# A change to a kernel

A Trainium2 kernel in Tile for eight cores. Each change is traced through the code before it is run; then its result is given, and at the end why.

## The inputs

From the reference program:

~~~python
D_MODEL = 1024
BATCH = 1
SEQ = 512
DEPTH = 1
GLA_HEADS = 4
GLA_DK = D_MODEL // 8
GLA_DV = D_MODEL // 4
GLA_GATE_RANK = 16
GLA_TAU = 16.0
GLA_CHUNK = 64
GLA_K_WIDTH = GLA_HEADS * GLA_DK
GLA_V_WIDTH = GLA_HEADS * GLA_DV
ATT_GROUPS = ((128, 1), (512, 4), (2048, 16))
ATT_HEADS_PER_GROUP = 8
ATT_HEAD_DIM = 64
ATT_BLOCK = 128
ROT_DIM = ATT_HEAD_DIM // 4
ROPE_THETA = 500000.0
ATT_QKV_WIDTH = len(ATT_GROUPS) * ATT_HEADS_PER_GROUP * ATT_HEAD_DIM
ATT_OUT_WIDTH = ATT_HEADS_PER_GROUP * ATT_HEAD_DIM
IN_SPLIT_SIZES = (GLA_K_WIDTH, GLA_K_WIDTH, GLA_V_WIDTH, GLA_V_WIDTH, GLA_GATE_RANK,
                  ATT_QKV_WIDTH, ATT_QKV_WIDTH, ATT_QKV_WIDTH, D_MODEL, D_MODEL)
IN_WIDTH = sum(IN_SPLIT_SIZES)
N_EXPERTS = 32
TOP_K = 4
EXPERT_FF = D_MODEL
SWIGLU_LIMIT = 7.0
SWIGLU_ALPHA = 1.702
MOE_BLOCK = 128
EPS = 1e-5
kernel_name = 'hybrid_gla_dilated_attn_moe'
_drawn_inputs = setup_float32
def setup_float32(seed: int = 0) -> dict:
    key = jax.random.key(0)
    ks = jax.random.split(key, 17)
    def nrm(k, shape, scale):
        return jax.random.normal(k, shape, jnp.float32) * scale
    return {
        'x': nrm(ks[0], (BATCH, SEQ, D_MODEL), 1.0),
        'norm_mix_g': 1.0 + nrm(ks[1], (DEPTH, D_MODEL), 0.02),
        'w_in': nrm(ks[2], (DEPTH, D_MODEL, IN_WIDTH), D_MODEL ** -0.5),
        'gla_gate_up': nrm(ks[3], (DEPTH, GLA_GATE_RANK, GLA_K_WIDTH), GLA_GATE_RANK ** -0.5),
        'gla_gate_bias': nrm(ks[4], (DEPTH, GLA_K_WIDTH), 0.1),
        'gla_norm_g': 1.0 + nrm(ks[5], (DEPTH, GLA_DV), 0.02),
        'w_branch_gla': nrm(ks[6], (DEPTH, GLA_V_WIDTH, D_MODEL), GLA_V_WIDTH ** -0.5),
        'w_branch_att': nrm(ks[7], (DEPTH, ATT_OUT_WIDTH, D_MODEL), ATT_OUT_WIDTH ** -0.5),
        'w_mix_out': nrm(ks[8], (DEPTH, D_MODEL, D_MODEL), D_MODEL ** -0.5),
        'norm_ffn_g': 1.0 + nrm(ks[9], (DEPTH, D_MODEL), 0.02),
        'router_w': nrm(ks[10], (DEPTH, D_MODEL, N_EXPERTS), D_MODEL ** -0.5),
        'router_b': nrm(ks[11], (DEPTH, N_EXPERTS), 0.01),
        'expert_w_gate_up': nrm(ks[12], (DEPTH, N_EXPERTS, D_MODEL, 2 * EXPERT_FF), D_MODEL ** -0.5),
        'expert_b_gate_up': nrm(ks[13], (DEPTH, N_EXPERTS, 2 * EXPERT_FF), 0.01),
        'expert_w_down': nrm(ks[14], (DEPTH, N_EXPERTS, EXPERT_FF, D_MODEL), EXPERT_FF ** -0.5),
        'expert_b_down': nrm(ks[15], (DEPTH, N_EXPERTS, D_MODEL), 0.01),
        'norm_final_g': 1.0 + nrm(ks[16], (D_MODEL,), 0.02),
    }
def setup_float32(seed=0):
    import zlib
    import numpy as np
    out = dict(_drawn_inputs(seed))
    spreads = {}
    factors = {'expert_b_gate_up': 8.0, 'expert_b_down': 8.0, 'norm_final_g': 2.859}
    for name, (base, spread) in spreads.items():
        noise = np.random.default_rng([zlib.crc32(name.encode()), seed]).standard_normal(out[name].shape)
        drawn = base * np.exp(spread * noise) if base else spread * noise
        out[name] = jnp.asarray(drawn.astype(out[name].dtype))
    for name, factor in factors.items():
        out[name] = (out[name] * factor).astype(out[name].dtype)
    return out
def setup_inputs():
    return {k: jnp.asarray(v).astype(jnp.bfloat16) for k, v in setup_float32(0).items()}
~~~

## The kernel

This version passes the check below.

~~~python
import numpy as np
import ml_dtypes
from concourse import mybir
import concourse.bass as bass
BF = mybir.dt.bfloat16
F32 = mybir.dt.float32
FH = mybir.dt.float16
A = mybir.AluOpType
AF = mybir.ActivationFunctionType
RG = [list(range(8))]
EPS = 1e-5
CAP = 96
ALLC = ("core_a", "core_b", "hbm")
def input_shard_spec():
    return {
        "gla_gate_up": (None, None, ("core_a", "core_b")),
        "gla_gate_bias": (None, ("core_a", "core_b")),
        "gla_norm_g": (None, "hbm"),
        "w_branch_gla": (None, None, ALLC),
        "w_branch_att": (None, None, ALLC),
        "w_mix_out": (None, ALLC, None),
        "expert_w_gate_up": (None, ALLC, None, None),
        "expert_b_gate_up": (None, ALLC, None),
        "expert_w_down": (None, ALLC, None, None),
    }
def _tables():
    bf = ml_dtypes.bfloat16
    ident = np.eye(128, dtype=np.float32)
    ii = np.arange(128)
    NEG = -1e30
    q, k = ii[:, None], ii[None, :]
    g0 = np.concatenate([np.where(k >= q, 0.0, NEG), np.where(k <= q, 0.0, NEG)], 1)
    def dil(d):
        off = np.where((q - k) % d == 0, 0.0, NEG)
        dg = np.where(((q - k) % d == 0) & (k <= q), 0.0, NEG)
        return np.concatenate([off, off, off, dg], 1)
    masks = np.concatenate([g0, dil(4), dil(16)], 1)
    j, i = ii[:, None], ii[None, :]
    glam = ((j // 64 == i // 64) & (j <= i)).astype(np.float32)
    ustrict = (j < i).astype(np.float32)
    rot = np.zeros((128, 128), np.float32)
    for h in range(2):
        for m in range(8):
            rot[h * 64 + m + 8, h * 64 + m] = 1
            rot[h * 64 + m, h * 64 + m + 8] = 1
    cb = np.concatenate([rot, glam, ustrict, masks], 1).astype(bf)
    ident = ident.astype(bf)
    inv = 500000.0 ** (-np.arange(8, dtype=np.float32) * (2.0 / 16))
    ang = (np.arange(512, dtype=np.float32)[:, None] * inv[None, :]).astype(np.float32)
    c, s = np.cos(ang).T, np.sin(ang).T
    C = np.ones((64, 512), np.float32)
    S = np.zeros((64, 512), np.float32)
    C[0:8] = c
    C[8:16] = c
    S[0:8] = -s
    S[8:16] = s
    ct = np.tile(C, (2, 1)).astype(np.float16)
    st = np.tile(S, (2, 1)).astype(np.float32)
    return ident, cb, ct, st
def kernel(tc, ins, outs):
    nc = tc.nc
    out = outs[0]
    id_np, cb_np, ct_np, st_np = _tables()
    id_d = nc.inline_tensor(id_np, name="id_tab")
    cb_d = nc.inline_tensor(cb_np, name="cb_tab")
    ct_d = nc.inline_tensor(ct_np, name="ct_tab")
    st_d = nc.inline_tensor(st_np, name="st_tab")
    pid = nc.sync.partition_id()
    hid = pid // 2
    oth = nc.s_assert_within(pid + 1 - 2 * (pid - 2 * hid), 0, 7)
    w_in = ins["w_in"]
    def dma(o, i):
        return nc.sync.dma_start(out=o, in_=i)
    def tt(o, a, b, op, eng=None):
        return (eng or nc.vector).tensor_tensor(out=o, in0=a, in1=b, op=op)
    def ts(o, i, s1, op0, s2=None, op1=None, eng=None):
        kw = {} if op1 is None else dict(op1=op1)
        return (eng or nc.vector).tensor_scalar(out=o, in0=i, scalar1=s1, scalar2=s2, op0=op0, **kw)
    def stt(o, a, s, b, op0, op1, **kw):
        return nc.vector.scalar_tensor_tensor(out=o, in0=a, scalar=s, in1=b, op0=op0, op1=op1, **kw)
    def act(o, i, f, **kw):
        return nc.scalar.activation(out=o, in_=i, func=f, **kw)
    def mm(o, l, r, st, sp, **kw):
        return nc.tensor.matmul(o, lhsT=l, rhs=r, start=st, stop=sp, **kw)
    def exch(out_, in_, **kw):
        with tc.collective(replica_groups=RG, shared_outs=[out_], sems=1) as cc:
            (s,) = cc.sems
            inc = cc.remote_dma_broadcast_einops(out_, in_, remote_sem=s, **kw)
            return cc.wait_inc(s, inc, acquire=[out_]).ins
    import contextlib
    es = contextlib.ExitStack()
    with es:
        cst = es.enter_context(tc.sbuf_pool(name="cst", bufs=1))
        wp = es.enter_context(tc.sbuf_pool(name="wp", bufs=3))
        pe_cm = tc.sbuf_pool(name="pe", bufs=1)
        pe = pe_cm.__enter__()
        psa = es.enter_context(tc.psum_pool(name="psa", bufs=4))
        pool = [psa]
        def ps(shape=(128, 512), dt=F32):
            return pool[0].tile(list(shape), dt, tag="ps", name="ps")
        def bank(tag, bufs, esz):
            n = 2048 if tag == "t2" else {"b8": 8192, "b4": 4096, "t1": 1024}[tag]
            def f(shape, dt, name):
                return cst.tile(shape, dt, tag=tag, bufs=bufs, name=name)
            return f
        b8 = bank("b8", 2, 0)
        b4 = bank("b4", 4, 0)
        t2 = bank("t2", 5, 0)
        t1 = bank("t1", 3, 0)
        ones = cst.tile([128, 128], BF, name="ones")
        nc.vector.memset(ones[:], 1.0)
        xT = pe.tile([128, 8, 512], FH, name="xT")
        rmask = pe.tile([128, 512], BF, name="rmask")
        nc.vector.memset(rmask[:], 1.0)
        nc.vector.memset(rmask[:].rearrange("p (c i) -> p c i", i=64)[:, :, 0:1], 0.0)
        def warm(rhs, n):
            p = ps()
            for i in range(n):
                mm(p[:, 0:rhs.shape[-1]], ones[:], rhs, True, True)
        ident = cst.tile([128, 128], BF, name="ident")
        dma(ident[:], id_d[:])
        x_sb = pe.tile([128, 4, 1024], BF, name="x_sb", offset=0)
        for b in range(4):
            dma(x_sb[:, b, :], ins["x"][0, b * 128:(b + 1) * 128, :])
        vr = pe.tile([26, 128], BF, name="vr")
        dma(vr[0:8, :], ins["norm_mix_g"][0].rearrange("(k p) -> k p", p=128))
        dma(vr[8:16, :], ins["norm_ffn_g"][0].rearrange("(k p) -> k p", p=128))
        dma(vr[16:24, :], ins["norm_final_g"].rearrange("(k p) -> k p", p=128))
        dma(vr[24:25, :], ins["gla_gate_bias"][0:1, :])
        dma(vr[25:26, :], ins["gla_norm_g"][0:1, :])
        c128 = pid * 128
        c64 = pid * 64
        def wload(dst, off, n):
            dma(dst, w_in[0, :, bass.ds(off, n)].rearrange("(k p) n -> p k n", p=128))
        R1 = 16384
        wV = pe.tile([128, 8, 464], BF, name="wV", offset=R1)
        wA = [pe.tile([128, 8, 128], BF, name="wA%d" % i, offset=R1 + 7424 + 2048 * i) for i in range(8)]
        R2 = R1 + 7424 + 16384
        wload(wA[0][:, :, 0:64], c64 + 3088, 64)
        wload(wA[0][:, :, 64:128], c64 + 3600, 64)
        wload(wV[:, :, 448:464], 3072, 16)
        wload(wV[:, :, 192:320], c128 + 1024, 128)
        wload(wV[:, :, 320:448], oth * 128 + 1024, 128)
        for g in range(3):
            wload(wV[:, :, g * 64:(g + 1) * 64], c64 + (6160 + g * 512), 64)
        wload(wA[1][:, :, 0:64], c64 + 4624, 64)
        wload(wA[1][:, :, 64:128], c64 + 5136, 64)
        cb = cst.tile([128, 128], BF, name="ustr")
        rg = pe.tile([128, 256], BF, name="rg")
        dma(rg[:], cb_d[:, 0:256])
        rot, glam = rg[:, 0:128], rg[:, 128:256]
        ct = pe.tile([128, 512], FH, name="ct", offset=R2 + 2048)
        dma(ct[:], ct_d[:])
        st = pe.tile([128, 512], F32, name="st", offset=R2)
        dma(st[:], st_d[:])
        wload(wA[2][:, :, 0:64], c64 + 4112, 64)
        wload(wA[2][:, :, 64:128], c64 + 5648, 64)
        gup = pe.tile([16, 128], BF, name="gup")
        dma(gup[:], ins["gla_gate_up"][0])
        wload(wA[3][:], hid * 128, 128)
        wload(wA[4][:], hid * 128 + 512, 128)
        masks = pe.tile([128, 1280], BF, name="masks")
        dma(masks[:], cb_d[:, 384:384 + 1280])
        mslice = lambda g, n: masks[:, {0: 256, 1: 768, 2: 1280}[g] - n:{0: 256, 1: 768, 2: 1280}[g]]
        wload(wA[5][:], c128 + 2048, 128)
        wload(wA[6][:], c128 + 7696, 128)
        wload(wA[7][:], c128 + 8720, 128)
        xo = pe.tile([64, 1024], BF, name="xo")
        dma(xo[:], ins["x"][0, bass.ds(c64, 64), :])
        wbg = t2([128, 8, 128], BF, "wbg")
        dma(wbg[:], ins["w_branch_gla"][0].rearrange("(s p) n -> p s n", p=128))
        wba = t2([64, 8, 128], BF, "wba")
        dma(wba[:], ins["w_branch_att"][0].rearrange("(s p) n -> p s n", p=64))
        wmix = t2([128, 1024], BF, "wmix")
        dma(wmix[:], ins["w_mix_out"][0])
        ustr = cb
        dma(ustr[:], cb_d[:, 256:384])
        rw_b = cst.tile([128, 8, 32], BF, name="rw_b")
        dma(rw_b[:], ins["router_w"][0].rearrange("(k p) n -> p k n", p=128))
        rb_b = cst.tile([64, 32], BF, name="rb_b")
        dma(rb_b[:], ins["router_b"][0:1, :].broadcast_to([64, 32]))
        bdn = cst.tile([32, 1024], BF, name="bdn")
        dma(bdn[:], ins["expert_b_down"][0])
        br = pe.tile([32, 256], BF, name="br")
        dma(br[:], ins["expert_b_gate_up"][0].rearrange("e (t n) -> (e t) n", n=256))
        def wsrc(e, i):
            return ins["expert_w_gate_up"][0, e, :, i * 1024:(i + 1) * 1024] if i < 2 else ins["expert_w_down"][0, e]
        def wtile(pool_, e, i, gate=None):
            t = pool_.tile([128, 8, 1024], BF, tag="w", name="w")
            src = wsrc(e, i)
            for q in range(4):
                if gate is not None:
                    with tc.issue_after(gate):
                        nc.gpsimd.tensor_copy(t[0:1, 2 * q, 0:1], ident[0:1, 0:1])
                dma(t[:, 2 * q:2 * q + 2], src[q * 256:(q + 1) * 256].rearrange("(k p) n -> p k n", p=128))
            return t
        wt = {}
        order = [(e, i) for e in range(4) for i in range(3)]
        for e, i in order[:3]:
            wt[e, i] = wtile(wp, e, i)
        identh = cst.tile([128, 128], FH, name="identh")
        mh1 = cst.tile([128, 1], F32, name="mh1")
        nc.vector.memset(mh1[:], -0.5)
        epst = cst.tile([128, 1], F32, name="epst")
        nc.vector.memset(epst[:], EPS)
        nc.scalar.preload_act_table_set("natural_log_exp_and_others")
        ssq = cst.tile([128, 4], F32, name="ssq")
        rss, xss, pts = [], [None] * 4, [None] * 4
        def x_sq(b):
            junk = pe.tile([128, 1024], BF, name="junk%d" % b, offset=12288 + 2048 * (b % 2))
            if b == 0:
                stt(junk[:], x_sb[:, b, :], 1.0, x_sb[:, b, :], A.mult, A.mult, accum_out=ssq[:, b:b + 1])
            else:
                act(junk[:], x_sb[:, b, :], AF.Square, accum_out=ssq[:, b:b + 1])
        def x_ts(b):
            rs = cst.tile([128, 1], F32, name="rs", bufs=4)
            ts(rs[:], ssq[:, b:b + 1], 1.0 / 1024, A.mult, EPS, A.add)
            nc.gpsimd.tensor_tensor(out=rs[:], in0=rs[:], in1=mh1[:], op=A.pow)
            rss.append(rs)
        def x_xs(b):
            xs = pe.tile([128, 1024], FH, name="xs%d" % b, offset=8192 + 2048 * (b % 2))
            ts(xs[:], x_sb[:, b, :], rss[b][:, 0:1], A.mult)
            p = ps(shape=(128, 1024), dt=FH)
            for k in range(8):
                nc.tensor.transpose(p[:, k * 128:(k + 1) * 128], xs[:, k * 128:(k + 1) * 128], identh[:])
            pts[b] = p
        def x_ev(b):
            pv = pts[b][:].rearrange("p (k j) -> p k j", k=8)
            tt(xT[:, 0:5, b * 128:(b + 1) * 128], pv[:, 0:5, :], gmix[:, 0:5].unsqueeze(2).broadcast_to([128, 5, 128]), A.mult)
            for k in range(5, 8):
                act(xT[:, k, b * 128:(b + 1) * 128], pv[:, k, :], AF.Copy, scale=gmix[:, k:k + 1])
        ET = mybir.EngineType
        with tc.manual_schedule(engines={ET.PE, ET.DVE, ET.Activation}):
            warm(rmask[:], 14)
            nc.vector.tensor_copy(identh[:], ident[:])
            for b in range(4):
                x_sq(b)
            p = ps(dt=BF)
            nc.tensor.transpose(p[:, 0:26], vr[:], ident[0:26, 0:26])
            vec = cst.tile([128, 26], F32, name="vec")
            gmix, gffn, gfin, gbias, gng = vec[:, 0:8], vec[:, 8:16], vec[:, 16:24], vec[:, 24:25], vec[:, 25:26]
            x_ts(0)
            x_ts(1)
            x_xs(0)
            nc.vector.tensor_copy(vec[:], p[:, 0:26])
            warm(rmask[:], 2)
            x_xs(1)
            x_ts(2)
            x_ev(0)
            warm(rmask[:], 2)
            x_xs(2)
            x_ts(3)
            x_ev(1)
            warm(rmask[:], 3)
            x_xs(3)
            x_ev(2)
            warm(rmask[:], 4)
            x_ev(3)
        def proj(t):
            p = ps()
            for k in range(8):
                mm(p[:], wA[t][:, k, :], xT[:, k, :], k == 0, k == 7)
            return p
        roped = [None] * 3
        lows = [None] * 3
        def rope_tile(t):
            p = proj(t)
            raw = pe.tile([128, 512], FH, name="raw%d" % t, offset=R2 + 3072 + 1024 * (t % 2))
            nc.scalar.copy(raw[:], p[:])
            p2 = ps()
            mm(p2[:], rot, raw[:], True, True)
            o = pe.tile([128, 512], FH, name="ro%d" % t)
            ta = pe.tile([128, 512], FH, name="ta")
            tt(o[:], raw[:], ct[:], A.mult, eng=nc.gpsimd)
            tt(ta[:], p2[:], st[:], A.mult)
            tt(o[:], o[:], ta[:], A.add)
            lo = pe.tile([64, 512], FH, name="lo%d" % t)
            nc.scalar.copy(lo[:], o[64:128, :])
            roped[t], lows[t] = o, lo
        rope_tile(0)
        avt = pe.tile([128, 4, 192], FH, name="avt")
        gvt = pe.tile([128, 4, 256], FH, name="gvt")
        glt = pe.tile([128, 4, 16], FH, name="glt")
        for b in range(4):
            p = ps()
            for k in range(8):
                mm(p[:, 0:464], xT[:, k, b * 128:(b + 1) * 128], wV[:, k, :], k == 0, k == 7)
            nc.vector.tensor_copy(glt[:, b, :], p[:, 448:464])
            nc.scalar.copy(avt[:, b, :], p[:, 0:192])
            nc.scalar.copy(gvt[:, b, :], p[:, 192:448])
        p = ps(dt=FH)
        for b in range(4):
            nc.tensor.transpose(p[0:16, b * 128:(b + 1) * 128], glt[:, b, :], identh[:])
        glrT = pe.tile([16, 512], FH, name="glrT", offset=12288)
        nc.vector.tensor_copy(glrT[:], p[0:16, :])
        zp = ps()
        mm(zp[:], gup[:], glrT[:], True, True)
        s32 = lambda name, i: pe.tile([128, 512], F32, name=name, offset=2048 * i)
        za, zm, bcs, e1, e2 = s32("za", 0), s32("zm", 1), s32("bcs", 2), s32("e1", 3), s32("e2", 4)
        act(za[:], zp[:], AF.Abs, bias=gbias)
        act(za[:], za[:], AF.Exp, scale=-1.0)
        act(za[:], za[:], AF.Ln, bias=1.0)
        ts(zm[:], zp[:], gbias, A.add, 0.0, A.min)
        tt(zm[:], zm[:], za[:], A.subtract)
        nc.vector.tensor_tensor_scan(out=bcs[:], data0=rmask[:], data1=zm[:], initial=0.0, op0=A.mult, op1=A.add)
        lnb = cst.tile([128, 1], F32, name="lnb")
        nc.vector.memset(lnb[:], float(np.log(128.0 ** -0.5)))
        dec = pe.tile([128, 8], F32, name="dec")
        act(e2[:], bcs[:], AF.Exp, scale=-1.0 / 16)
        act(dec[:], bcs[:].rearrange("p (c i) -> p c i", i=64)[:, :, 63], AF.Exp, scale=1.0 / 16)
        act(e1[:], bcs[:], AF.Exp, scale=1.0 / 16, bias=lnb[:, 0:1])
        rope_tile(1)
        rope_tile(2)
        qT = [roped[0][0:64, :], lows[0][:], roped[2][0:64, :]]
        kT = [roped[1][0:64, :], lows[1][:], lows[2][:]]
        qe = pe.tile([128, 512], BF, name="qe")
        ke = pe.tile([128, 512], BF, name="ke")
        kd = pe.tile([128, 512], BF, name="kd")
        ysa = t1([64, 512], FH, "ysa")
        oh = []
        def gla_k():
            p = proj(4)
            tt(ke[:], p[:], e2[:], A.mult)
            tt(kd[:].rearrange("p (c i) -> p c i", i=64), ke[:].rearrange("p (c i) -> p c i", i=64),
               dec[:].unsqueeze(2).broadcast_to([128, 8, 64]), A.mult)
            p = proj(3)
            tt(qe[:], p[:], e1[:], A.mult)
        def gla_state():
            p = ps(dt=BF)
            for b in range(4):
                nc.tensor.transpose(p[:, b * 128:(b + 1) * 128], kd[:, b * 128:(b + 1) * 128], ident[:])
            kdt = pe.tile([128, 4, 128], BF, name="kdt")
            nc.scalar.copy(kdt[:].rearrange("p b n -> p (b n)"), p[:])
            atp = ps()
            for b in range(4):
                s = slice(b * 128, (b + 1) * 128)
                mm(atp[:, s], ke[:, s], qe[:, s], True, True)
            at = pe.tile([128, 512], BF, name="at")
            tt(at[:].rearrange("p (b i) -> p b i", b=4), atp[:].rearrange("p (b i) -> p b i", b=4),
               glam.unsqueeze(1).broadcast_to([128, 4, 128]), A.mult)
            sprev = None
            up = [None, None]
            stb = pe.tile([128, 7, 256], BF, name="stb", offset=12288)
            for n in range(7):
                h0 = (n % 2) * 64
                if n % 4 < 2:
                    up[n % 2] = ps()
                pn = up[n % 2][:, (n % 4) // 2 * 256:(n % 4) // 2 * 256 + 256]
                mm(pn, kdt[h0:h0 + 64, n // 2, :], gvt[h0:h0 + 64, n // 2, :], True, True)
                stf = pe.tile([128, 256], F32, name="stf", bufs=2)
                if n == 0:
                    nc.vector.tensor_copy(stf[:], pn)
                else:
                    stt(stf[:], sprev[:], dec[:, n:n + 1], pn, A.mult, A.add)
                sprev = stf
                nc.gpsimd.tensor_copy(stb[:, n, :], stf[:])
            for half in range(2):
                p = ps()
                vs = slice(half * 128, half * 128 + 128)
                for b in range(4):
                    mm(p[:, b * 128:(b + 1) * 128], gvt[:, b, vs], at[:, b * 128:(b + 1) * 128], True, False, skip_group_check=True)
                    for n in (2 * b, 2 * b + 1):
                        if n > 0:
                            mm(p[:, n * 64:(n + 1) * 64], stb[:, n - 1, vs], qe[:, n * 64:(n + 1) * 64], False, n == 2 * b + 1, skip_group_check=True)
                oh.append(p)
        def sigm(o, z, tmp):
            ts(tmp, z, -80.0, A.max)
            act(tmp, tmp, AF.Exp, scale=-1.0)
            act(tmp, tmp, AF.Ln, bias=1.0)
            act(o, tmp, AF.Exp, scale=-1.0)
        s32b = lambda name: pe.tile([128, 512], F32, name=name, offset={"gz": R1 + 7424 + 6144, "gs": R1 + 7424 + 8192, "rsd": R2, "gt": R2 + 3072}[name])
        gs, gz = s32b("gs"), s32b("gz")
        def gla_gr():
            p = proj(5)
            ts(gz[:], p[:], gng, A.mult)
            sigm(gs[:], p[:], gs[:])
            tt(gz[:], gz[:], gs[:], A.mult)
        def gla_out():
            ssp = ps()
            for half in (1, 0):
                sq = pe.tile([128, 512], BF, name="sq%d" % half, offset=R1 + 5120 + 1024 * half)
                act(sq[:], oh[half][:], AF.Square)
                mm(ssp[:], ones[:], sq[:], half == 1, half == 0)
            rsd = s32b("rsd")
            act(rsd[:], ssp[:], AF.Ln, scale=1.0 / 256, bias=epst[:, 0:1])
            act(rsd[:], rsd[:], AF.Exp, scale=-0.5)
            tt(gz[:], gz[:], oh[0][:], A.mult)
            ysg = pe.tile([128, 512], FH, name="ysg")
            tt(ysg[:], gz[:], rsd[:], A.mult)
            yg_all = b8([128, 8, 512], FH, "yg_all")
            exch(yg_all[:], ysg[:], repeat="R p f -> S p R f")
            return yg_all
        def att(qb):
            nks = [min(qb + 1, 2), qb + 1, qb + 1]
            nblk = sum(nks)
            tot = nblk * 128
            parts = [[0, 1], [2]] if nblk > 8 else [[0, 1, 2]]
            mx = pe.tile([128, 8], F32, name="mx", bufs=2)
            pr = pe.tile([128, 1280], FH, name="pr%d" % qb, offset=R1 + 2560 * (qb % 2))
            done = []
            base = 0
            for pi, gs_ in enumerate(parts):
                sc = pool[0].tile([128, 1024], F32, tag="sc", bufs=2, name="sc")
                segs = []
                off = 0
                for g in gs_:
                    n = nks[g] * 128
                    a = off
                    while a < off + n:
                        e_ = min((a // 512 + 1) * 512, off + n)
                        segs.append((g, a, e_, a - off, n))
                        a = e_
                    off += n
                for g, a, e_, o, n in segs:
                    mm(sc[:, a:e_], ident[:], mslice(g, n)[:, o:o + e_ - a], a % 512 == 0, False, skip_group_check=True)
                for g, a, e_, o, n in segs:
                    k0 = (qb + 1) * 128 - n + o
                    mm(sc[:, a:e_], qT[g][:, qb * 128:(qb + 1) * 128], kT[g][:, k0:k0 + e_ - a], False, True, skip_group_check=True)
                nc.vector.tensor_reduce(out=mx[:, 4 * pi:4 * pi + 1], in_=sc[:, 0:off], axis=mybir.AxisListType.X, op=A.max)
                done.append((sc, off, base))
                base += off
            if len(parts) > 1:
                tt(mx[:, 0:1], mx[:, 0:1], mx[:, 4:5], A.max)
            ts(mx[:, 1:2], mx[:, 0:1], -0.125, A.mult)
            for pi, (sc, n, o) in enumerate(done):
                act(pr[:, o:o + n], sc[:, 0:n], AF.Exp, scale=0.125, bias=mx[:, 1:2], accum_out=mx[:, 2 + 3 * pi:3 + 3 * pi])
            if len(parts) > 1:
                tt(mx[:, 2:3], mx[:, 2:3], mx[:, 5:6], A.add)
            nc.vector.reciprocal(mx[:, 3:4], mx[:, 2:3])
            ts(pr[:, 0:tot], pr[:, 0:tot], mx[:, 3:4], A.mult)
            prT = pe.tile([128, 10, 128], FH, name="prT%d" % qb, offset=R1 + 7424 + 2560 * (qb % 2))
            for s0 in range(0, nblk, 5):
                m = min(5, nblk - s0)
                p = ps(shape=(128, 1024), dt=FH)
                for i in range(m):
                    nc.tensor.transpose(p[:, i * 128:(i + 1) * 128], pr[:, (s0 + i) * 128:(s0 + i + 1) * 128], identh[:])
                cp = nc.vector.tensor_copy if s0 else nc.scalar.copy
                cp(prT[:, s0:s0 + m, :].rearrange("p a b -> p (a b)"), p[:, 0:m * 128])
            blk = 0
            otp = ps()
            for g in range(3):
                for kb in range(qb + 1 - nks[g], qb + 1):
                    mm(otp[0:64, 0:128], avt[:, kb, g * 64:(g + 1) * 64], prT[:, blk, :], blk == 0, blk == nblk - 1)
                    blk += 1
            nc.scalar.copy(ysa[:, qb * 128:(qb + 1) * 128], otp[0:64, 0:128])
        sgs = []
        def gates():
            for t in (6, 7):
                p = proj(t)
                z = cst.tile([128, 512], FH, name="sg%d" % t)
                zt = s32b("gt")
                sigm(z[:], p[:], zt[:])
                sgs.append(z)
        gla_k()
        gla_gr()
        gla_state()
        att(3)
        att(2)
        yg_all = gla_out()
        gates()
        att(1)
        att(0)
        ya_all = b8([64, 8, 512], FH, "ya_all")
        m1 = exch(ya_all[:], ysa[:], repeat="R p f -> S p R f")
        p = ps(dt=BF)
        for k in range(8):
            nc.tensor.transpose(p[:, k * 64:(k + 1) * 64], xo[:, k * 128:(k + 1) * 128], ident[0:64, 0:64])
        xoT = t1([128, 512], BF, "xoT")
        nc.scalar.copy(xoT[:], p[:])
        p = ps(dt=BF)
        for two in range(2):
            nc.tensor.transpose(p[:, two * 32:two * 32 + 32], br[:, bass.ds(two, 128, step=2)], ident[0:32, 0:32])
        bgu = cst.tile([128, 2, 4, 8], F32, name="bgu")
        nc.vector.tensor_copy(bgu[:].rearrange("p a b c -> p (a b c)"), p[:, 0:64])
        rw = cst.tile([128, 8, 32], F32, name="rw")
        tt(rw[:], rw_b[:], gffn.unsqueeze(2).broadcast_to([128, 8, 32]), A.mult, eng=nc.gpsimd)
        rbf = cst.tile([64, 32], F32, name="rbf")
        nc.gpsimd.tensor_copy(rbf[:], rb_b[:])
        pe_cm.__exit__(None, None, None)
        wp2 = es.enter_context(tc.sbuf_pool(name="wp2", bufs=5, reuse_waits="tile"))
        wt[order[3]] = wtile(wp2, *order[3])
        wt[order[4]] = wtile(wp2, *order[4], gate=m1)
        pg = ps()
        for s in range(8):
            mm(pg[:], wbg[:, s, :], yg_all[:, s, :], s == 0, s == 7)
        mg = t2([128, 512], F32, "mg")
        tt(mg[:], pg[:], sgs[0][:], A.mult)
        pat = ps()
        for s in range(8):
            mm(pat[:], wba[:, s, :], ya_all[:, s, :], s == 0, s == 7)
        mgb = t1([128, 512], BF, "mgb")
        mga = cst.tile([128, 512], F32, name="mga")
        tt(mga[:], pat[:], sgs[1][:], A.mult)
        tt(mgb[:], mg[:], mga[:], A.add)
        rcv2 = []
        for hf in range(2):
            snd2 = b4([128, 8, 4, 64], BF, "snd2")
            for d in range(4):
                dt = hf * 4 + d
                p = ps()
                mm(p[:], wmix[:, dt * 128:(dt + 1) * 128], mgb[:], True, True)
                src = p[:].rearrange("p (r j) -> p r j", r=8)
                if dt % 2:
                    nc.vector.tensor_copy(snd2[:, :, d, :], src)
                else:
                    nc.scalar.copy(snd2[:, :, d, :], src)
            r_ = b4([128, 8, 256], BF, "rcv2")
            m2 = exch(r_[:], snd2[:].rearrange("p r d j -> p r (d j)"), rearrange="R p S f -> S p R f")
            rcv2.append(r_)
        warm(snd2[:].rearrange("p r d j -> p (r d j)")[:, 0:512], 4)
        wt[order[5]] = wtile(wp2, *order[5], gate=m2)
        hT = cst.tile([128, 512], F32, name="hT")
        hnTb = t1([128, 512], FH, "hnTb")
        sp_ = ps()
        lp = ps()
        for hf in range(2):
            s_ = slice(hf * 256, hf * 256 + 256)
            hp = ps()
            mm(hp[:, 0:256], ident[:], xoT[:, s_], True, False)
            for s in range(8):
                mm(hp[:, 0:256], ident[:], rcv2[hf][:, s, :], False, s == 7)
            nc.vector.tensor_copy(hT[:, s_], hp[:, 0:256])
            sq2 = cst.tile([128, 256], BF, name="sq2", bufs=2)
            act(sq2[:], hT[:, s_], AF.Square)
            nc.vector.tensor_copy(hnTb[:, s_], hT[:, s_])
            for k in range(4):
                mm(sp_[0:64, 0:1], sq2[:, k * 64:(k + 1) * 64], ones[:, 0:1], hf == 0 and k == 0, hf == 1 and k == 3)
            for k in range(4):
                kk = hf * 4 + k
                mm(lp[0:64, 0:32], hT[:, kk * 64:(kk + 1) * 64], rw[:, kk, :], kk == 0, kk == 7)
        def rstd_of(sp, nm_):
            r = cst.tile([64, 1], F32, name=nm_)
            ts(r[:], sp[0:64, 0:1], 1.0 / 1024, A.mult, EPS, A.add)
            nc.gpsimd.tensor_tensor(out=r[:], in0=r[:], in1=mh1[0:64, :], op=A.pow)
            return r
        r2 = rstd_of(sp_, "r2")
        p = ps(shape=(128, 1024), dt=FH)
        for k in range(8):
            nc.tensor.transpose(p[0:64, k * 128:(k + 1) * 128], hnTb[:, k * 64:(k + 1) * 64], identh[:])
        hnk = t2([64, 1024], FH, "hnk")
        act(hnk[:], p[0:64, :], AF.Copy, scale=r2[:, 0:1])
        lg = cst.tile([64, 32], F32, name="lg")
        stt(lg[:], lp[0:64, 0:32], r2[:, 0:1], rbf[:], A.mult, A.add)
        mx8 = cst.tile([64, 8], F32, name="mx8")
        nc.vector.max(out=mx8[:], in_=lg[:])
        nm = cst.tile([64, 1], F32, name="nm")
        ts(nm[:], mx8[:, 0:1], -1.0, A.mult)
        gex = cst.tile([64, 32], F32, name="gex")
        act(gex[:], lg[:], AF.Exp, bias=nm[:, 0:1])
        gsum = cst.tile([64, 2], F32, name="gsum")
        nc.vector.memset(mx8[:, 4:8], 3.0e38)
        lg2 = cst.tile([64, 32], F32, name="lg2")
        nc.vector.match_replace(out=lg2[:], in_to_replace=mx8[:], in_values=lg[:], imm_value=-3.0e38)
        msk = cst.tile([64, 32], F32, name="msk")
        tt(msk[:], lg2[:], lg[:], A.not_equal)
        stt(gex[:], gex[:], 1.0, msk[:], A.mult, A.mult, accum_out=gsum[:, 0:1])
        nc.vector.reciprocal(gsum[:, 1:2], gsum[:, 0:1])
        gd = cst.tile([64, 32], F32, name="gd")
        ts(gd[:], gex[:], gsum[:, 1:2], A.mult)
        ga = cst.tile([128, 4, 4], F32, name="ga")
        exch(ga[:], gd[:], rearrange="R (j p) (S e) -> S (R p) j e", sizes=dict(j=4, p=16))
        warm(hnTb[:], 16)
        hn_all = cst.tile([128, 4, 1024], FH, name="hn_all")
        m3 = exch(hn_all[:], hnk[:], repeat="R (j p) f -> S (R p) j f", sizes=dict(j=4, p=16))
        for n_ in range(6, 8):
            wt[order[n_]] = wtile(wp2, *order[n_], gate=m3)
        gdb = cst.tile([64, 32], BF, name="gdb")
        nc.vector.tensor_copy(gdb[:], gd[:])
        p = ps(dt=BF)
        nc.tensor.transpose(p[0:32, 0:64], gdb[:], ident[0:64, 0:64])
        gdT = cst.tile([32, 64], BF, name="gdT")
        nc.vector.tensor_copy(gdT[:], p[0:32, 0:64])
        pqs = [pool[0].tile([128, 1024], F32, tag="sc", bufs=2, name="pq%d" % i) for i in range(2)]
        for t_ in pqs:
            nc.vector.memset(t_[:], 0.0)
        for n_ in range(8, 12):
            wt[order[n_]] = wtile(wp if n_ < 11 else wp2, *order[n_])
        mk = cst.tile([128, 16], BF, name="mk")
        gav = ga[:].rearrange("p j e -> p (j e)")
        ts(mk[:], gav, 0.0, A.is_gt)
        pp = ps()
        mm(pp[:, 0:16], ustr[:], mk[:], True, False, skip_group_check=True)
        for sh in (1, 2, 3):
            mm(pp[:, 4 * sh:16], ones[:], mk[:, 0:16 - 4 * sh], False, False, skip_group_check=True)
        pos = cst.tile([128, 16], F32, name="pos")
        ts(pos[:], mk[:], -10000.0, A.mult, 10000.0, A.add)
        tt(pos[:], pos[:], pp[:, 0:16], A.add)
        for j in range(4):
            mm(pp[:, 16:20], ones[:], mk[:, 4 * j:4 * j + 4], False, j == 3, skip_group_check=True)
        cnt = cst.tile([1, 4], mybir.dt.int32, name="cnt")
        ts(cnt[:], pp[0:1, 16:20], 1.0, A.max, float(CAP), A.min)
        iot = cst.tile([128, CAP], FH, name="iot")
        nc.gpsimd.iota(iot[:], pattern=[[1, CAP]], base=0, channel_multiplier=0, allow_small_or_imprecise_dtypes=True)
        P = cst.tile([128, 4, 4, CAP], FH, name="P")
        for e in range(4):
            for j in range(4):
                ts(P[:, j, e, :], iot[:], pos[:, j * 4 + e:j * 4 + e + 1], A.is_equal)
        xg = b8([128, 8, 4, CAP], BF, "xg")
        for eh in range(2):
            for k in range(8):
                p = ps()
                for j in range(4):
                    mm(p[:, 0:2 * CAP], hn_all[:, j, k * 128:(k + 1) * 128], P[:, j, 2 * eh:2 * eh + 2, :].rearrange("p e s -> p (e s)"), j == 0, j == 3)
                o = xg[:, k, 2 * eh:2 * eh + 2, :].rearrange("p e s -> p (e s)")
                if k % 2:
                    ts(o, p[:, 0:2 * CAP], gffn[:, k:k + 1], A.mult)
                else:
                    act(o, p[:, 0:2 * CAP], AF.Copy, scale=gffn[:, k:k + 1])
        srs = [nc.tensor.shape_register(e) for e in range(4)]
        regs = [nc.tensor.value_load(cnt[0:1, e:e + 1], min_val=1, max_val=CAP) for e in range(4)]
        nc.tensor.move_shape(srs, [((1, regs[e]), (1, 1), (1, 1), (1, 1)) for e in range(4)])
        PT = [t2([CAP, 2, 512], FH, "PT") for _ in range(2)]
        ysb = b8([CAP, 4, 1024], BF, "ysb")
        def pgt(e):
            pgm = cst.tile([128, 4, CAP], FH, name="pgm", bufs=2)
            for j in range(4):
                c = j * 4 + e
                ts(pgm[:, j, :], iot[:], pos[:, c:c + 1], A.is_equal, gav[:, c:c + 1], A.mult)
            p = ps(dt=FH)
            for j in range(4):
                nc.tensor.transpose(p[0:CAP, j * 128:(j + 1) * 128], pgm[:, j, :], identh[:])
            nc.scalar.copy(PT[e // 2][:, e % 2, :], p[0:CAP, :])
        def gate_up(e):
            aT = []
            for q in range(2):
                pq = pqs[q]
                for two in (0, 1):
                    for f in range(4):
                        ft = q * 4 + f
                        for k in range(8):
                            mm(pq[:, two * 512 + f * CAP:two * 512 + (f + 1) * CAP].shape_from_register(srs[e]), wt[e, q][:, k, bass.ds(f * 256 + two, 128, step=2)], xg[:, k, e, :].shape_from_register(srs[e]), k == 0, k == 7)
                pgu = [pq[:, 0:512], pq[:, 512:1024]]
                m_ = lambda name, bufs: cst.tile([128, 4, CAP], FH if name != "ub" else BF, name=name, tag=name, bufs=bufs)
                pv = lambda p: p[:, 0:4 * CAP].rearrange("p (f s) -> p f s", f=4)
                bb = lambda two: bgu[:, two, e, q * 4:q * 4 + 4].unsqueeze(2).broadcast_to([128, 4, CAP])
                gb = cst.tile([128, 4, CAP], F32, name="gb", bufs=1)
                tt(gb[:], pv(pgu[0]), bb(0), A.add)
                ts(gb[:], gb[:], 7.0, A.min)
                gl = m_("gl", 2)
                act(gl[:], gb[:], AF.Sigmoid, scale=1.702)
                ub = cst.tile([128, 4, CAP], F32, name="ub", bufs=1)
                tt(ub[:], pv(pgu[1]), bb(1), A.add)
                ts(ub[:], ub[:], 7.0, A.min, -7.0, A.max)
                a_ = m_("aT", 4)
                tt(gb[:], gb[:], gl[:], A.mult)
                stt(a_[:], ub[:], 1.0, gb[:], A.add, A.mult)
                aT.append(a_)
            return aT
        def down(e, aT):
            for hh in range(2):
                p = ps()
                for f in range(8):
                    mm(p[0:CAP, :], aT[f // 4][:, f % 4, :], wt[e, 2][:, f, hh * 512:(hh + 1) * 512], f == 0, f == 7)
                cp = nc.scalar.copy if hh else nc.vector.tensor_copy
                cp(ysb[:, e, hh * 512:(hh + 1) * 512], p[0:CAP, :])
        prev = None
        for e in range(4):
            cur = gate_up(e)
            pgt(e)
            if prev is not None:
                down(e - 1, prev)
            prev = cur
        down(3, prev)
        rcv4 = []
        for hf in range(2):
            snd4 = b4([128, 8, 4, 64], BF, "snd4")
            for d in range(4):
                k = hf * 4 + d
                p = ps()
                for e in range(4):
                    mm(p[:], ysb[:, e, k * 128:(k + 1) * 128], PT[e // 2][:, e % 2, :], e == 0, e == 3)
                src = p[:].rearrange("p (j r q) -> p j r q", j=4, r=8)
                dst = snd4[:, :, d, :].rearrange("p r (j q) -> p j r q", j=4)
                if k % 2:
                    nc.vector.tensor_copy(dst, src)
                else:
                    nc.scalar.copy(dst, src)
            r_ = b4([128, 8, 256], BF, "rcv4")
            exch(r_[:], snd4[:].rearrange("p r d j -> p r (d j)"), rearrange="R p S f -> S p R f")
            rcv4.append(r_)
        h2b = t1([128, 512], BF, "h2b")
        sp4 = ps()
        for hf in range(2):
            s_ = slice(hf * 256, hf * 256 + 256)
            fp = ps()
            for k in range(4):
                kk = hf * 4 + k
                mm(fp[:, k * 64:(k + 1) * 64], bdn[:, kk * 128:(kk + 1) * 128], gdT[:], k == 0, False, skip_group_check=True)
            for s in range(8):
                mm(fp[:, 0:256], ident[:], rcv4[hf][:, s, :], False, s == 7, skip_group_check=True)
            h2 = cst.tile([128, 256], F32, name="h2", bufs=1)
            tt(h2[:], fp[:, 0:256], hT[:, s_], A.add)
            sq4 = cst.tile([128, 256], BF, name="sq2", bufs=2)
            act(sq4[:], h2[:], AF.Square)
            v3 = lambda ap: ap.rearrange("p (k j) -> p k j", k=4)
            tt(v3(h2b[:, s_]), v3(h2[:]), gfin[:, hf * 4:hf * 4 + 4].unsqueeze(2).broadcast_to([128, 4, 64]), A.mult)
            for k in range(4):
                mm(sp4[0:64, 0:1], sq4[:, k * 64:(k + 1) * 64], ones[:, 0:1], hf == 0 and k == 0, hf == 1 and k == 3)
        r4 = rstd_of(sp4, "r4")
        p = ps(shape=(128, 1024), dt=BF)
        for k in range(8):
            nc.tensor.transpose(p[0:64, k * 128:(k + 1) * 128], h2b[:, k * 64:(k + 1) * 64], ident[:])
        ob = t2([64, 1024], BF, "ob")
        for hf in range(2):
            s_ = slice(hf * 512, hf * 512 + 512)
            if hf:
                ts(ob[:, s_], p[0:64, s_], r4[:, 0:1], A.mult)
            else:
                act(ob[:, s_], p[0:64, s_], AF.Copy, scale=r4[:, 0:1])
            oall = b4([128, 4, 512], BF, "oall")
            exch(oall[:], ob[:, s_], repeat="R (j p) f -> S (R p) j f", sizes=dict(j=4, p=16))
            for j in range(4):
                eng = nc.sync if j % 2 else nc.scalar
                eng.dma_start(out=out[0].rearrange("(r j p) f -> j r p f", r=8, j=4)[j, :, :, s_], in_=oall[:, j, :])
~~~

## The check

Each version is built for the chip and then run in the instruction-level simulator with its race detector on. The run must end, and the outputs must be finite and agree with the reference within bounds. A version can fail by a data race, a semaphore race, a deadlock, NaN or inf, wrong values, a read of memory that it has not written, or a refusal by the build. The simulator fills memory that was never written with NaN and refuses most reads of bytes that still belong to an earlier tile. Tile gives a tile its slot at its first write; tiles of one tag take their slots in the order in which the code first writes them, while other ready work may be reordered; a deadlock over slots is found when the kernel is built.

## Change 1, to the kernel above

~~~diff
--- before.py
+++ after.py
@@ -488,13 +488,13 @@
         pat = ps()
         for s in range(8):
             mm(pat[:], wba[:, s, :], ya_all[:, s, :], s == 0, s == 7)
-        mgb = t1([128, 512], BF, "mgb")
+        mgb = t1([128, 512], FH, "mgb")
         mga = cst.tile([128, 512], F32, name="mga")
         tt(mga[:], pat[:], sgs[1][:], A.mult)
         tt(mgb[:], mg[:], mga[:], A.add)
         rcv2 = []
         for hf in range(2):
-            snd2 = b4([128, 8, 4, 64], BF, "snd2")
+            snd2 = b4([128, 8, 4, 64], FH, "snd2")
             for d in range(4):
                 dt = hf * 4 + d
                 p = ps()
@@ -504,7 +504,7 @@
                     nc.vector.tensor_copy(snd2[:, :, d, :], src)
                 else:
                     nc.scalar.copy(snd2[:, :, d, :], src)
-            r_ = b4([128, 8, 256], BF, "rcv2")
+            r_ = b4([128, 8, 256], FH, "rcv2")
             m2 = exch(r_[:], snd2[:].rearrange("p r d j -> p r (d j)"), rearrange="R p S f -> S p R f")
             rcv2.append(r_)
         warm(snd2[:].rearrange("p r d j -> p (r d j)")[:, 0:512], 4)
@@ -518,7 +518,7 @@
             hp = ps()
             mm(hp[:, 0:256], ident[:], xoT[:, s_], True, False)
             for s in range(8):
-                mm(hp[:, 0:256], ident[:], rcv2[hf][:, s, :], False, s == 7)
+                mm(hp[:, 0:256], identh[:], rcv2[hf][:, s, :], False, s == 7)
             nc.vector.tensor_copy(hT[:, s_], hp[:, 0:256])
             sq2 = cst.tile([128, 256], BF, name="sq2", bufs=2)
             act(sq2[:], hT[:, s_], AF.Square)
@@ -589,6 +589,14 @@
             mm(pp[:, 16:20], ones[:], mk[:, 4 * j:4 * j + 4], False, j == 3, skip_group_check=True)
         cnt = cst.tile([1, 4], mybir.dt.int32, name="cnt")
         ts(cnt[:], pp[0:1, 16:20], 1.0, A.max, float(CAP), A.min)
+        thr = cst.tile([1, 4, 5], F32, name="thr")
+        for i in range(5):
+            ts(thr[:, :, i], pp[0:1, 16:20], float(CAP * (i + 1)), A.is_gt)
+        npf = cst.tile([1, 5], F32, name="npf")
+        nc.vector.tensor_reduce(out=npf[:, 0:4], in_=thr[:], op=A.add, axis=mybir.AxisListType.X)
+        nc.vector.tensor_reduce(out=npf[:, 4:5], in_=npf[:, 0:4], op=A.add, axis=mybir.AxisListType.X)
+        npi = cst.tile([1, 5], mybir.dt.int32, name="npi")
+        nc.vector.tensor_copy(npi[:], npf[:])
         iot = cst.tile([128, CAP], FH, name="iot")
         nc.gpsimd.iota(iot[:], pattern=[[1, CAP]], base=0, channel_multiplier=0, allow_small_or_imprecise_dtypes=True)
         P = cst.tile([128, 4, 4, CAP], FH, name="P")
@@ -609,9 +617,10 @@
         srs = [nc.tensor.shape_register(e) for e in range(4)]
         regs = [nc.tensor.value_load(cnt[0:1, e:e + 1], min_val=1, max_val=CAP) for e in range(4)]
         nc.tensor.move_shape(srs, [((1, regs[e]), (1, 1), (1, 1), (1, 1)) for e in range(4)])
+        nps = [nc.values_load(npi[0:1, i:i + 1], min_val=0, max_val=20) for i in range(5)]
         PT = [t2([CAP, 2, 512], FH, "PT") for _ in range(2)]
         ysb = b8([CAP, 4, 1024], BF, "ysb")
-        def pgt(e):
+        def pgt(e, dst=None):
             pgm = cst.tile([128, 4, CAP], FH, name="pgm", bufs=2)
             for j in range(4):
                 c = j * 4 + e
@@ -619,16 +628,19 @@
             p = ps(dt=FH)
             for j in range(4):
                 nc.tensor.transpose(p[0:CAP, j * 128:(j + 1) * 128], pgm[:, j, :], identh[:])
-            nc.scalar.copy(PT[e // 2][:, e % 2, :], p[0:CAP, :])
-        def gate_up(e):
+            nc.scalar.copy(PT[e // 2][:, e % 2, :] if dst is None else dst, p[0:CAP, :])
+        def gate_up(e, w=None, xs_=None):
             aT = []
+            dyn = (lambda ap: ap.shape_from_register(srs[e])) if w is None else (lambda ap: ap)
+            w = w or [wt[e, 0], wt[e, 1]]
+            xs_ = xg[:, :, e, :] if xs_ is None else xs_
             for q in range(2):
                 pq = pqs[q]
                 for two in (0, 1):
                     for f in range(4):
                         ft = q * 4 + f
                         for k in range(8):
-                            mm(pq[:, two * 512 + f * CAP:two * 512 + (f + 1) * CAP].shape_from_register(srs[e]), wt[e, q][:, k, bass.ds(f * 256 + two, 128, step=2)], xg[:, k, e, :].shape_from_register(srs[e]), k == 0, k == 7)
+                            mm(dyn(pq[:, two * 512 + f * CAP:two * 512 + (f + 1) * CAP]), w[q][:, k, bass.ds(f * 256 + two, 128, step=2)], dyn(xs_[:, k, :]), k == 0, k == 7)
                 pgu = [pq[:, 0:512], pq[:, 512:1024]]
                 m_ = lambda name, bufs: cst.tile([128, 4, CAP], FH if name != "ub" else BF, name=name, tag=name, bufs=bufs)
                 pv = lambda p: p[:, 0:4 * CAP].rearrange("p (f s) -> p f s", f=4)
@@ -646,13 +658,15 @@
                 stt(a_[:], ub[:], 1.0, gb[:], A.add, A.mult)
                 aT.append(a_)
             return aT
-        def down(e, aT):
+        def down(e, aT, w=None, dst=None):
+            w = w or wt[e, 2]
+            dst = ysb[:, e, :] if dst is None else dst
             for hh in range(2):
                 p = ps()
                 for f in range(8):
-                    mm(p[0:CAP, :], aT[f // 4][:, f % 4, :], wt[e, 2][:, f, hh * 512:(hh + 1) * 512], f == 0, f == 7)
+                    mm(p[0:CAP, :], aT[f // 4][:, f % 4, :], w[:, f, hh * 512:(hh + 1) * 512], f == 0, f == 7)
                 cp = nc.scalar.copy if hh else nc.vector.tensor_copy
-                cp(ysb[:, e, hh * 512:(hh + 1) * 512], p[0:CAP, :])
+                cp(dst[:, hh * 512:(hh + 1) * 512], p[0:CAP, :])
         prev = None
         for e in range(4):
             cur = gate_up(e)
@@ -661,6 +675,34 @@
                 down(e - 1, prev)
             prev = cur
         down(3, prev)
+        acc = b8([128, 8, 512], BF, "acc")
+        nc.vector.memset(acc[:], 0.0)
+        with tc.If(nps[4] > 0):
+            xf = t2([128, 8, CAP], BF, "xf")
+            yf = t2([CAP, 1024], BF, "yf")
+            PTf = t1([CAP, 512], FH, "PTf")
+            w = [wp.tile([128, 8, 1024], BF, tag="w", name="w") for i in range(3)]
+            for e in range(4):
+                with tc.For_i(0, nps[e], 1):
+                    pe_ = pos[:].rearrange("p (j e) -> p j e", e=4)[:, :, e]
+                    ts(pe_, pe_, -float(CAP), A.add)
+                    for i in range(3):
+                        dma(w[i][:], wsrc(e, i).rearrange("(k p) n -> p k n", p=128))
+                    Pf = cst.tile([128, 4, CAP], FH, name="pgm", bufs=2)
+                    for j in range(4):
+                        ts(Pf[:, j, :], iot[:], pos[:, j * 4 + e:j * 4 + e + 1], A.is_equal)
+                    for k in range(8):
+                        p = ps()
+                        for j in range(4):
+                            mm(p[:, 0:CAP], hn_all[:, j, k * 128:(k + 1) * 128], Pf[:, j, :], j == 0, j == 3)
+                        ts(xf[:, k, :], p[:, 0:CAP], gffn[:, k:k + 1], A.mult)
+                    a_ = gate_up(e, w, xf)
+                    pgt(e, PTf[:])
+                    down(e, a_, w[2], yf[:])
+                    for k in range(8):
+                        p = ps()
+                        mm(p[:], yf[:, k * 128:(k + 1) * 128], PTf[:], True, True)
+                        tt(acc[:, k, :], acc[:, k, :], p[:], A.add)
         rcv4 = []
         for hf in range(2):
             snd4 = b4([128, 8, 4, 64], BF, "snd4")
@@ -671,10 +713,7 @@
                     mm(p[:], ysb[:, e, k * 128:(k + 1) * 128], PT[e // 2][:, e % 2, :], e == 0, e == 3)
                 src = p[:].rearrange("p (j r q) -> p j r q", j=4, r=8)
                 dst = snd4[:, :, d, :].rearrange("p r (j q) -> p j r q", j=4)
-                if k % 2:
-                    nc.vector.tensor_copy(dst, src)
-                else:
-                    nc.scalar.copy(dst, src)
+                tt(dst, src, acc[:, k, :].rearrange("p (j r q) -> p j r q", j=4, r=8), A.add)
             r_ = b4([128, 8, 256], BF, "rcv4")
             exch(r_[:], snd4[:].rearrange("p r d j -> p r (d j)"), rearrange="R p S f -> S p R f")
             rcv4.append(r_)
~~~

### Trace

1. The diff, hunk by hunk.
 - `mgb`, `snd2`, `rcv2` go BF to FH (tags t1, b4). The `hp` sums use `identh`.
 - New `thr` [1,4,5], `npf` [1,5], `npi` [1,5] in cst, fed from `pp[0:1, 16:20]`.
 - `nps`: five `values_load` calls on `npi`.
 - `pgt`, `gate_up`, `down` gain optional operands.
 - New `acc` (tag b8), zeroed. A `tc.If(nps[4] > 0)` holds four `For_i` loops with `xf`, `yf` (t2), `PTf` (t1), three `w` (wp) and `Pf` (name "pgm").
 - The `snd4` evacuation becomes `tt(dst, src, acc...)` on DVE.

2. Dtype hunk. Is any FH operand mismatched? `mm(p[:], wmix..., mgb[:])` is BF stationary against FH moving, both 2-byte. `snd2` and `r_` are both FH, so `exch` moves equal types. `mm(hp, identh, rcv2)` is FH by FH, into a group opened by BF by BF with start True; PSUM accumulates in fp32. `identh` is copied from `ident` in the manual section long before. Sizes stay 4096 bytes for b4 and 1024 for t1. FH has more mantissa than BF, and values of order one to ten stay in its range. Nothing breaks.

3. Counts. `thr[:, :, i]` is a [1,4] output with step 5, from [1,4] in PSUM, on DVE; that is one PSUM input. Thresholds are 96, 192, 288, 384, 480. A count of 64 gives 0 passes; 97 gives 1; 512 gives 5, and 96 + 5·96 = 576 covers 512. All 20 elements of `thr` are written by i = 0..4 before the reduce. `npf[:, 4:5]` reads `npf[:, 0:4]`, written by the preceding reduce on the same engine. The Trainium skill warns that DVE does not make such a read-after-write safe without a semaphore; these are Tile tiles, so Tile generates that wait. Sums are fp32, so no low-precision accumulation. The maximum total is 20, which equals `max_val=20`. `npi` is written whole before it is loaded.

4. SBUF space, summed because it is near the limit. Per partition, with 32-byte padding:
 - Tags: b8 16384, b4 16384, t2 10240, t1 3072, together 46080.
 - Up to `lnb`: ones, ident, ustr, identh 1024; rw_b 512; rb_b 64; bdn 2048; mh1, epst, ssq, lnb 128; rs 128; vec 128; together 4032.
 - sg6 and sg7 2048, bgu 256, rw 1024, rbf 128, mga 2048, hT 2048, sq2 1024: running 12608.
 - r2 through gd: 32+128+32+32+128+32+128+128+128 = 768, running 13376. ga 64, hn_all 8192, gdb 64, gdT 128, mk 32, pos 64, cnt 32, iot 192: 22144.
 - P 3072, pgm 1536, gb 1536, gl 1536, ub 1536, aT 3072, h2 1024, r4 32: 35488.
 cst is 81568. wp is 49152, wp2 81920; total 212640. Added: thr 96, npf 32, npi 32, giving 212800. 224 KiB less 16 KiB is 212992, so at most 192 bytes remain. Would `Pf` open a new tag of 1536 bytes? It is named "pgm" with bufs=2; likewise `sq4` is named "sq2" in the old code, and a separate slot for it would already have put the old total at 213664, above the limit. So the name is the tag, and `Pf` shares. The pe phase is about 79.8 KB, less than wp2's 81920. The fit is narrow but holds.

5. Tag b8, two slots. Order of first writes: yg_all, ya_all, xg, ysb, acc. xg takes yg_all's slot, ysb takes ya_all's, acc takes xg's. xg's last reader is `gate_up(3)`. Does the fallback read xg? `xs_ = xg[...] if xs_ is None else xs_` with `xf` passed skips it. So acc's memset waits on PE matmuls that depend on nothing later. No cycle.

6. Tag t2, five slots: wbg, wba, wmix, mg, hnk, then PT0 and PT1 over wbg and wba, xf and yf over mg and wmix, ob over hnk. wmix is last read by the mix loop, mg by `tt(mgb...)`, hnk by the m3 exchange; all precede the If. `xf` is 8·96·2 = 1536 bytes, `yf` 2048; both fit. Tag t1: ysa, xoT, mgb, hnTb, then PTf and h2b over mgb and xoT (last read in `hp`). Tag w in wp: order[8..10], which are (2,2), (3,0), (3,1), come after the first three; fallback `w` follow them, freed by `down(2)` and `gate_up(3)`. Both are before the If. Slot order is acyclic.

7. Helper edits in the static path. `dyn(xs_[:, k, :])` with `xs_ = xg[:, :, e, :]` yields the same [128,96] view as `xg[:, k, e, :]`. `w = w or [wt[e,0], wt[e,1]]` picks the old weights; q indexes them identically. `down`'s `dst[:, hh*512:...]` on `ysb[:, e, :]` is the old slice. `pgt`'s dst is the old PT slice. No value changes.

8. One fallback trip, expert 0. `pe_` is a [128,4] view with step 4, shifted by -96; unselected entries near 10000 stay above 9500 after 5 trips, never in 0..95. A token at position 100 becomes 4 and matches `iot`. `Pf` is fully written over j, `xf` over k = 0..7, `w` by three DMAs, all before `gate_up`. Without the shape register, matmuls fill 4·96 = 384 columns per half of `pq`, each half within one 512-column bank. `down` writes all 96 rows of `yf`, `pgt` all of `PTf`, then `yf.T @ PTf` contracts 96. `acc` adds one PSUM input and one SBUF input, legal on DVE. With zero trips nothing reads these tiles outside the If.

9. Could cores diverge around a collective? The If holds no `exch`. A core that skips goes on to the rcv4 exchange, which a slower core joins later. The loop back edge resets semaphores after a drain and barrier, with no earlier exchange outstanding, since each ends in `wait_inc`. Does the If usually run? The mean load is 512·4/32 = 64 per expert, and the old kernel dropped everything past 96 and was still accepted, so overflow is absent or slight.

10. The `snd4` evacuation: `dst` has free dims (j,r,q) with steps 16, 256, 1, which is three; the Trainium skill gives tensor_tensor three 3-D patterns, and partitions are counted apart, so it fits. `src` and `acc[:, k, :]` have the same [128,4,8,16] shape. `acc` is all zeros when the If is skipped, because the memset stands outside it. k = hf·4 + d covers 0..7.

11. Weighing. No fault is established. The riskiest accesses are the `tc.If`/`For_i` tiles first written inside a loop, closed by the slots in step 6 being free beforehand, and the read of `acc`, closed by `nc.vector.memset(acc[:], 0.0)` outside the If. The residual risk is the narrow space margin and the build's handling of nested runtime control flow. The forecast is a pass.

Verdict before the run: it passes the check (chance of passing: 70 in 100).

### Result

The version passed the check.

## Why change 1 passed

A near version deadlocked:

~~~text
concourse.bass_interp.DeadlockException: Deadlock detected!
Tile xf_2083 (needed by I-2049, BassTileConditionalBlock from kernel.py::680) is waiting for a slot of tag 't2' of pool 'cst' (bufs=5); only 2 of that tag's slots are held (by PT_1320, PT_1321), but this control-flow block can't start until as many are free as its body uses.
If the tiles on a line above must be live at the same time, raise bufs= for their tag or give some of them another tag.
Core 0, ins I-3208, InstMatmult from kernel.py::84 deadlocked waiting for instruction I-2915, InstMatmult from kernel.py::84 to start in instruction I-3208
[cut]
~~~

From that version to this one:

~~~diff
--- before.py
+++ after.py
@@ -679,13 +679,17 @@
         nc.vector.memset(acc[:], 0.0)
         with tc.If(nps[4] > 0):
+            xf = t2([128, 8, CAP], BF, "xf")
+            yf = t2([CAP, 1024], BF, "yf")
+            PTf = t1([CAP, 512], FH, "PTf")
+            w = [wp.tile([128, 8, 1024], BF, tag="w", name="w") for i in range(3)]
             for e in range(4):
                 with tc.For_i(0, nps[e], 1):
                     pe_ = pos[:].rearrange("p (j e) -> p j e", e=4)[:, :, e]
                     ts(pe_, pe_, -float(CAP), A.add)
-                    w = [wtile(wp, e, i) for i in range(3)]
+                    for i in range(3):
+                        dma(w[i][:], wsrc(e, i).rearrange("(k p) n -> p k n", p=128))
                     Pf = cst.tile([128, 4, CAP], FH, name="pgm", bufs=2)
                     for j in range(4):
                         ts(Pf[:, j, :], iot[:], pos[:, j * 4 + e:j * 4 + e + 1], A.is_equal)
-                    xf = t2([128, 8, CAP], BF, "xf")
                     for k in range(8):
                         p = ps()
@@ -694,7 +698,5 @@
                         ts(xf[:, k, :], p[:, 0:CAP], gffn[:, k:k + 1], A.mult)
                     a_ = gate_up(e, w, xf)
-                    PTf = t1([CAP, 512], FH, "PTf")
                     pgt(e, PTf[:])
-                    yf = t2([CAP, 1024], BF, "yf")
                     down(e, a_, w[2], yf[:])
                     for k in range(8):
~~~

The easiest place to break is the space for tiles used only inside `tc.If(nps[4] > 0)`. The deciding rule comes from the message, read here for the tiles made inside the block: a control-flow block cannot start until as many slots of a tag are free as its body uses (likely no more than `bufs` of them).

Tag `t2` has 5 slots. `PT` holds 2 across the block, since `PT[e // 2]` is read again by the `snd4` matmuls after it, so 3 are free. In the near version `xf = t2(...)` and `yf = t2(...)` stood inside the `For_i` body, traced for four experts: 8 tiles, which 3 free slots cannot meet. `PT` cannot leave, because its later reader follows the block; hence the deadlock on `xf_2083`. It was found while building, so no program existed.

Here `xf` and `yf` are made once under the `If` and all four loops reuse them: 2 needed, 3 free. `PTf` and the three `w` likewise became one set; `w` needs all 3 slots of `wp`, freed by `down(2)` and `gate_up(3)`.

`Pf` and `pgm` still repeat in the loops with 2 slots, and that passed. Likely the need is capped at `bufs`, and nothing holds that tag across the block (inferred, no run isolates it).

On a chip. No chip run of this version is shown, and a pass in the simulator leaves that open.

The trace in hindsight. Step 6 decided it: it counted one `xf`, one `yf`, one `PTf` and three `w`, each with a freed slot. It did not state the rule that the whole block waits for all its slots at once, nor count the tags still filled inside the loops.

Step 9 is false in "since each ends in `wait_inc`": that call only declares a count and executes nothing. Later accesses of the acquired buffers wait; the earlier exchanges are met because `yg_all`, `ya_all`, `rcv2`, `ga` and `hn_all` are all read before the block.

The space sum recounts: 212640 + 160 = 212800, leaving at most 192 bytes, and the pass settles that doubt. Step 9's "absent or slight" overflow is a guess; whether the fallback ran is not shown.

To carry over. When tiles of a shared tag are made inside a conditional or loop block, count every one the traced body uses, over all unrolled copies (likely no more than `bufs` of them, as the repeated `pgm` tiles suggest), against `bufs` less the slots held across the block by tiles that are made before it and used again only after it.
